# A change to a kernel

A Trainium2 kernel in raw Bass. Each change is traced through the code before it is run; then its result is given, and at the end why.

## The inputs

From the reference program:

~~~python
D_MODEL = 1024
BATCH = 1
SEQ = 1024
DEPTH = 1
ATTN_HEADS = 8
ATTN_KV_GROUPS = 2
HEAD_DIM = 64
IDX_HEADS = 4
IDX_DIM = 64
TOPK_MAX = 256
Q_BLOCK = 128
NUM_BUCKETS = 32
MAX_DISTANCE = 128
HGRN_HEADS = 4
HGRN_DIM = 128
HGRN_CHUNK = 64
CONV_W = 512
CONV_K = 3
D_FF = 4 * D_MODEL
ATTN_W = ATTN_HEADS * HEAD_DIM
KV_W = ATTN_KV_GROUPS * HEAD_DIM
HGRN_W = HGRN_HEADS * HGRN_DIM
N_BRANCH = 3
EPS = 1e-6
SPLITS = (ATTN_W, KV_W, KV_W,
          IDX_HEADS * IDX_DIM, IDX_DIM, IDX_HEADS,
          HGRN_W, HGRN_W, HGRN_W, HGRN_W,
          CONV_W, CONV_W, CONV_W,
          N_BRANCH * D_MODEL)
D_IN_PROJ = sum(SPLITS)
MLA_HEADS = 4
QK_NOPE_DIM = 128
QK_ROPE_DIM = 64
QK_DIM = QK_NOPE_DIM + QK_ROPE_DIM
V_HEAD_DIM = 128
Q_LORA_RANK = 512
KV_LORA_RANK = 256
MLA_WIDTH = MLA_HEADS * V_HEAD_DIM
ROPE_THETA = 10000.0
POOL_WINDOWS = (2, 4, 8, 16)
POOL_GROUPS = len(POOL_WINDOWS)
POOL_WIDTH = D_MODEL - MLA_WIDTH
POOL_GROUP_DIM = POOL_WIDTH // POOL_GROUPS
def setup_inputs(seed=0):
    out = dict(first_inputs(seed))
    for name, value in second_inputs(seed + 1).items():
        if name != "x":
            out[name + "_2"] = value
    return out
def setup_inputs(seed=0):
    import zlib
    import numpy as np
    out = dict(_drawn_inputs(seed))
    spreads = {}
    factors = {'q_norm_g': 8.0,
     'k_norm_g': 8.0,
     'hgrn_norm_g': 8.0,
     'ln_mlp_g': 3.107,
     'q_norm_g_2': 8.0,
     'kv_norm_g_2': 8.0,
     'ln_b_2': 2.87}
    for name, (base, spread) in spreads.items():
        noise = np.random.default_rng([zlib.crc32(name.encode()), seed]).standard_normal(out[name].shape)
        drawn = base * np.exp(spread * noise) if base else spread * noise
        out[name] = __import__('jax').numpy.asarray(drawn.astype(out[name].dtype))
    for name, factor in factors.items():
        out[name] = (out[name] * factor).astype(out[name].dtype)
    return out
~~~

## The kernel

This version passes the check below. Parts that the changes do not touch are left out, as marked.

~~~python
from contextlib import ExitStack
import numpy as np
import concourse.bass as bass
from concourse import mybir
F32 = mybir.dt.float32
F32R = mybir.dt.float32r
I32 = mybir.dt.int32
ACT = mybir.ActivationFunctionType
ALU = mybir.AluOpType
AX = mybir.AxisListType
P = 128
S = 1024
D = 1024
NT = D // P
NB = S // P
# ... lines 16 to 21 left out
HG_HEADS = 4
LEVELS = 7
CONV_T = 4
# ... lines 25 to 33 left out
N_QK, N_CONV, N_HG, N_GATE = 9, 12, 16, 24
# ... lines 35 to 43 left out
FIRST = {}
# ... lines 45 to 58 left out
def shape_constants():
# ... lines 60 to 94 left out
    masks = np.zeros((P, LEVELS + 1, P), np.int32)
    for lv in range(LEVELS):
        m = 64 >> lv
        same = (i[:, None] // (2 * m)) == (i[None, :] // (2 * m))
        masks[:, lv, :] = same & ((i[:, None] // m) % 2 == 0) & ((i[None, :] // m) % 2 == 1)
    masks[:, LEVELS, :] = np.eye(P, dtype=np.int32)
# ... lines 101 to 103 left out
for _name, _w in (("ln_mix", 8), ("ln_mlp", 8), ("hg_norm", 1), ("q_norm", 1), ("k_norm", 1), ("conv", 12),
                  ("pool_scale", 4), ("q_norm_2", 4), ("kv_norm_2", 2), ("ln_g", 8), ("ln_b", 8)):
    SMALL[_name] = (_c, _w)
    _c += _w
N_SMALL = _c
def attention_uses(st, heads):
    uses, n = [("qk", st, 0)], NB * heads
    for i in range(n + 3):
        uses += [("qk", st, i + 1)] * (i + 1 < n)
# ... lines 113 to 123 stand in the diff
def misc_plan():
    uses = [("stat", "x"), "iwT"]
    uses += [("idx", b, h) for b in range(2, NB) for h in range(IDX_HEADS)]
    uses += ["vT"] + [("bias", h) for h in range(HEADS)]
    uses += [key for key in GATE_PHASE if key[0] != "G"]
    uses += attention_uses(0, HEADS)
    uses += ["ss1"]
    uses += [("pool", g) for g in range(4)]
    uses += [("stat", "xq"), ("stat", "xkv"), ("swap", 0), ("swap", 1), ("swap", 2)]
    uses += [("v2T", h) for h in range(MLA_HEADS)]
    uses += attention_uses(1, MLA_HEADS)
    uses += ["mu", ("stat", "var")]
    plan, ready, free = {}, [0, 0], [0, 0]
    for m, key in enumerate(uses):
        s = m % 2
        ready[s] += not (isinstance(key, tuple) and key[0] == "stat")
# ... lines 140 to 142 left out
STATS = [("x", NT)] + [(("qk", j), 1) for j in range(5)] + [(("hg", h), 1) for h in range(HG_HEADS)]
STATS += [("xq", 4), ("xkv", 2), ("var", NT)]
STAT_BASE, STAT_NO = {}, {}
_c = 0
for _i, (_k, _w) in enumerate(STATS):
    STAT_BASE[_k], STAT_NO[_k] = _c, _i
    _c += _w
def build(nc, t):
    with ExitStack() as ctx:
        BASE = 16512
        MISC = misc_plan()
        def sem(name):
            return ctx.enter_context(nc.semaphore(name))
        def at(name, kb, shape, dt=F32):
            return nc.alloc_sbuf_tensor_at(name, shape, dt, offset=BASE + int(kb * 1024))
# ... lines 158 to 165 left out
        V1 = at("V1", 152, [P, NB, P])
# ... lines 167 to 171 left out
        iw = at("iw", 195, [P, NB, IDX_HEADS])
# ... lines 173 to 175 left out
        hmask = at("hmask", 195.5, [P, LEVELS + 1, P], I32)
        rstd = at("rstd", 199.5, [P, S])
        assert 184 * 1024 + N_CST * 4 <= 194.5 * 1024 and N_SMALL * 4 <= 512
        hq = at("hq", 88, [P, 4, S])
        hG = at("hG", 104, [P, S])
        hk = at("hk", 108, [P, S])
        hE = at("hE", 112, [P, 2, S])
        hW = at("hW", 120, [P, 2, S])
        hattn = at("hattn", 128, [P, NB, P])
        hiT = at("hiT", 132, [P, NB, P])
        hkT = at("hkT", 136, [P, NB, P])
# ... lines 187 to 192 stand in the diff
        ysp = at("ysp", 24, [P, 12, 2, S], F32R)
        gates = at("gates", 120, [P, 2, 3, S])
        prod = at("prod", 144, [P, 2, S])
        mixed = at("mixed", 152, [P, NT, S])
        xB = at("xB", 88, [P, NT, S])
        tmpn = at("tmpn", 158, [P, 2, S])
# ... lines 199 to 227 left out
        proj = nc.dram_tensor("proj", (N_CONV + N_HG + N_GATE, P, S), F32, kind="Internal").ap()
        ydram = nc.dram_tensor("ydram", (8, P, S), F32, kind="Internal").ap()
        att_dram = nc.dram_tensor("att_dram", (P, 5 * S), F32, kind="Internal").ap()
        pen_dram = nc.dram_tensor("pen_dram", (P, 4608), F32, kind="Internal").ap()
        skew = nc.dram_tensor("skew", (HEADS, P, 384), F32, kind="Internal")
# ... lines 233 to 241 left out
        spilled = [sem(f"spilled{i}") for i in range(4)]
        squares = sem("squares")
        squares_used = sem("squares_used")
        rstd_ok = sem("rstd_ok")
# ... lines 246 to 257 left out
        toep_in = sem("toep_in")
        parked = sem("parked")
        att_in = sem("att_in")
        pen_in = sem("pen_in")
        gate_ok = sem("gate_ok")
        ss_sq = sem("ss_sq")
# ... lines 264 to 270 stand in the diff
        hk_raw = sem("hk_raw")
        hk_ok = sem("hk_ok")
        expo = sem("expo")
        decay = sem("decay")
        weighted = sem("weighted")
        hfin = sem("hfin")
        l_ok = sem("l_ok")
# ... lines 278 to 301 left out
        def SM(name, j=0):
            a = SMALL[name][0]
            return small[:, a + j:a + j + 1]
        EPSV = C("rope")[:, 1:2]
        LNEPSV = C("rope")[:, 2:3]
        def mpair(key):
            return pair[2 + MISC[key][0]]
        def wait_ready(eng, key):
            s, r, _ = MISC[key]
            eng.wait_ge(ready[s], r)
        def wait_done(eng, key):
            s, _, f = MISC[key]
            eng.wait_ge(free[s], f + 1)
# ... lines 315 to 320 left out
        def F(key):
            return free[MISC[key][0]]
# ... lines 323 to 334 left out
        def _(sp):
            def load_units(name, first, count, kt):
                src = t[name]
                def body(n, par, hn, rel):
                    if isinstance(n, int) and n < 2:
                        pass
                    else:
                        sp.wait_ge(w_split, n - 1)
                    row = src[rel, :, :] if isinstance(rel, int) else \
                        src[bass.ds(rel, 1), :, :].rearrange("a p n -> p (a n)")
                    sp.dma_start(raw[:, par, 0:kt * P], row).then_inc(w_in[par], 16)
                units(sp, first, count, 2, body)
            sp.dma_start(cst[:, :], t["cst"]).then_inc(consts_in, 16)
            sp.dma_start(small[:, :], t["small"]).then_inc(consts_in, 16)
            sp.dma_start(rb[:, :], t["rel_bias"]).then_inc(consts_in, 16)
            sp.dma_start(hmask[:, :, :].rearrange("p a b -> p (a b)"), t["masks"]).then_inc(consts_in, 16)
            for j in range(NT):
                sp.dma_start(X0[:, j, :], t["xT"][j * P:(j + 1) * P, :]).then_inc(x_in[0], 16)
            load_units("w_in", 0, N_IN, 8)
            sp.wait_ge(skew_out, 16 * HEADS)
            sp.wait_ge(y_made, CONV_T + HG_HEADS)
            sp.wait_ge(y_out, 16 * (CONV_T + HG_HEADS))
            sp.dma_start(att[:, 3:8, :].rearrange("p a b -> p (a b)"), att_dram).then_inc(att_in, 16)
            sp.dma_start(pen[:, :], pen_dram).then_inc(pen_in, 16)
            for h in range(HEADS):
                src = bass.AP(skew, h * P * 384 + 127, [[383, P], [1, 256]])
                sp.dma_start(toep[:, h, :], src).then_inc(toep_in, 16)
            for k in range(8):
                if k >= 2:
                    sp.wait_ge(lo_ok, NT + 4 + k - 1)
                sp.dma_start(sq[:, k % 2, :], ydram[k]).then_inc(yin_in[k % 2], 16)
            load_units("w_up", FIRST["up"], N_UP, 4)
            sp.wait_ge(mixed_ok, NT)
            for j in range(NT):
                sp.dma_start(xB[:, j, :], t["xT"][j * P:(j + 1) * P, :]).then_inc(x_in[1], 16)
# ... lines 370 to 375 left out
            for k in range(NT):
                sp.wait_ge(fin_ok, k + 1)
                sp.dma_start(t["outT"][k * P:(k + 1) * P, :], fin[:, k % 2, :]).then_inc(fin_out[k % 2], 16)
            for k in range(2):
                sp.wait_ge(fin_out[k], 16 * (NT // 2))
        @block.gpsimd
        def _(pool):
            def split_units(first, count, kt):
                def body(n, par, hn, rel):
# ... lines 385 to 391 left out
                    nc.gpsimd.tensor_tensor(w_lo[:, par, 0:w], raw[:, par, 0:w],
                                            w_hi[:, par, 0:w].bitcast(F32), ALU.subtract).then_inc(w_split, 1)
# ... lines 394 to 403 left out
        def _(pe):
# ... lines 405 to 434 left out
            def stat(key, name, srcs_n):
                base = STAT_BASE[key]
                wait_room(pe, stat_key(key))
                for k in range(srcs_n):
                    c = base + k
                    pe.wait_ge(squares, c + 1)
# ... lines 441 to 476 left out
            transposes("vT", lambda c: att[:, 8, c * P:(c + 1) * P], NB)
            for h in range(HEADS):
                key = ("bias", h)
                wait_room(pe, key)
                nc.tensor.matmul(mpair(key)[:, 0:384], rb[:, h:h + 1].broadcast_to([BUCKETS, P]),
                                 C("bucket", BUCKETS), start=True, stop=True).then_inc(R(key), 1)
            products(N_QK, N_CONV + N_HG, 8, hA, lA, 4)
            n = N_IN - N_GATE
            for key in GATE_PHASE:
                h = key[1] if len(key) > 1 else None
                if key[0] == "G":
                    product(n, n % 2, n // 2, 8, hA, lA)
                    n += 1
                elif key[:2] == ("stat", "qk"):
                    stat(("qk", key[2]), "mean64", 1)
# ... lines 492 to 498 stand in the diff
                    if lv < LEVELS:
                        pe.wait_ge(weighted, h * (LEVELS + 1) + lv + 1)
                        ks, qs = hW[:, lv % 2, :], hW[:, lv % 2, :]
                    else:
                        pe.wait_ge(hk_ok, h + 1)
                        ks, qs = hk[:, :], hq[:, 0, :]
                    wait_room(pe, key)
                    for c in range(NB):
                        cc = slice(c * P, (c + 1) * P)
                        mm = nc.tensor.matmul(mpair(key)[:, cc], ks[:, cc], qs[:, cc], start=True, stop=True)
                    mm.then_inc(R(key), 1)
                elif key[0] == "kT":
                    pe.wait_ge(weighted, (h + 1) * (LEVELS + 1))
                    transposes(key, lambda c: hW[:, 1, c * P:(c + 1) * P], NB)
                elif key[0] == "dS":
                    wait_done(pe, ("kT", h))
                    wait_done(pe, ("iT", h))
                    wait_room(pe, key)
                    for c in range(NB - 1):
                        mm = nc.tensor.matmul(mpair(key)[:, c * P:(c + 1) * P], hkT[:, c, :], hiT[:, c, :],
                                              start=True, stop=True)
                    mm.then_inc(R(key), 1)
                elif key[0] == "o":
                    wait_done(pe, ("dS", h))
                    wait_done(pe, ("lv", h, LEVELS))
                    wait_done(pe, ("lv", h, LEVELS - 1))
                    pe.wait_ge(hfin, h + 1)
# ... lines 526 to 533 left out
            def attention(st, heads, dv, buf, logits, values, i0, b0):
                N = NB * heads
                def qk(i):
                    key = ("qk", st, i)
                    wait_room(pe, key)
                    logits(i // heads, i % heads, mpair(key)).then_inc(R(key), 1)
# ... lines 540 to 645 left out
            for r in range(3):
                key = ("swap", r)
                src = qr[:, r, :] if r < 2 else kr[:, :]
# ... lines 649 to 681 left out
        def _(act):
            steps = [0]
            def step(ins):
                steps[0] += 1
                ins.then_inc(act_step, 1)
                act.wait_ge(act_step, steps[0])
            def stat(key, srcs, room, eps=EPSV, src_ok=None):
                base = STAT_BASE[key]
                mk = stat_key(key)
                for k, src in enumerate(srcs):
# ... lines 692 to 696 left out
                    nc.scalar.activation(sq[:, c % 2, :], src, ACT.Square).then_inc(squares, 1)
                act.wait_ge(squares_used, base + len(srcs))
                root(mk, room, eps)
            def root(mk, room, eps):
                if room:
                    act.wait_ge(*room)
                nc.scalar.activation(rstd[:, :], mpair(mk)[:, :], ACT.Ln, bias=eps).then_inc(F(mk), 1)
                wait_done(act, mk)
                nc.scalar.activation(rstd[:, :], rstd[:, :], ACT.Exp, scale=-0.5).then_inc(rstd_ok, 1)
# ... lines 706 to 714 left out
            def read_unit(n, par, hn, dst, func):
                act.wait_ge(unit_mm, n + 1)
                nc.scalar.activation(dst, pair[par][:, :], func).then_inc(unit_out[par], 1)
            for n in range(N_QK):
# ... lines 719 to 724 left out
                if n == 2:
                    c = 0
                    for b in range(2, NB):
                        for h in range(IDX_HEADS):
# ... lines 729 to 732 left out
                            nc.scalar.activation(sq[:, c % 2, 0:w], mpair(("idx", b, h))[:, 0:w], ACT.Relu) \
                              .then_inc(F(("idx", b, h)), 1)
                            c += 1
            wait_ready(act, "vT")
            nc.scalar.copy(V1[:, :, :].rearrange("p a b -> p (a b)"), mpair("vT")[:, :]).then_inc(F("vT"), 1)
            act.wait_ge(idx_used, 6 * IDX_HEADS)
            for h in range(HEADS):
# ... lines 740 to 743 left out
                nc.scalar.mul(sq[:, h % 2, 0:384], mpair(key)[:, 0:384], float(HD) ** 0.5).then_inc(F(key), 1)
                wait_done(act, key)
                act.dma_start(skew.ap()[h], sq[:, h % 2, 0:384]).then_inc(skew_out, 16)
            def spill(first, quads, funcs, peel):
                def quad(i, q):
                    for s in range(4):
                        n = first + s
                        a = i * 4 + n
                        rel = i * 4 + (n - N_QK)
                        if q != 0:
                            act.wait_ge(spilled[s], (i + (first - N_QK) // 4) * 16)
# ... lines 755 to 757 left out
                        dst = proj[rel, :, :] if isinstance(rel, int) else \
                            proj[bass.ds(rel, 1), :, :].rearrange("a p n -> p (a n)")
                        act.dma_start(dst, stage[:, s, :]).then_inc(spilled[s], 16)
                if peel:
                    quad(0, 0)
                with act.Fori(int(peel), quads) as i:
                    quad(i, None)
# ... lines 765 to 781 stand in the diff
                if key[0] == "G":
                    s = (n - N_QK) % 4
                    act.wait_ge(spilled[s], 16 * ((n - N_QK) // 4))
                    read_unit(n, n % 2, n // 2, stage[:, s, :], ACT.Copy)
                    act.wait_ge(unit_out[n % 2], n // 2 + 1)
                    act.dma_start(proj[n - N_QK], stage[:, s, :]).then_inc(spilled[s], 16)
                    n += 1
                    gates_read += 1
                    if gates_read == 2:
                        act.wait_ge(rstd_used, 5)
                        act.dma_start(att_dram, att[:, 3:8, :].rearrange("p a b -> p (a b)")) \
                           .then_inc(parked, 16)
                        act.dma_start(pen_dram, pen[:, :]).then_inc(parked, 16)
                        for s in range(4):
# ... lines 796 to 806 stand in the diff
                elif key[0] == "stat":
                    h = key[2]
# ... lines 809 to 831 stand in the diff
                elif key[0] == "kT":
# ... lines 833 to 838 stand in the diff
                N = NB * heads
                for i in range(N + 1):
                    if i < N:
                        w = n_keys(st, i // heads)
                        act.wait_ge(nm_ok, i0 + i + 1)
                        if i >= 2:
                            act.wait_ge(pT_ps, i0 + i - 1)
                        nc.scalar.activation(buf["Pm"][:, i % 2, 0:w], buf["L"][:, i % 2, 0:w], ACT.Exp,
                                             bias=tiny[:, 12 + i % 4:13 + i % 4],
# ... lines 848 to 855 left out
            for b in (NB - 2, NB - 1):
# ... lines 857 to 897 left out
            def high_x(n, par, hn, rel):
                act.wait_ge(unit_out[par], hn + 1)
                dst, src = tile(actA, rel, 0), tile(xB, rel)
                nc.scalar.copy(dst, src).then_inc(hi_ok, 1)
# ... lines 902 to 930 left out
            for h in range(MLA_HEADS):
# ... lines 932 to 935 left out
                nc.scalar.copy(V2[:, :, h * P:(h + 1) * P],
                               mpair(key)[:, :].rearrange("p (a b) -> p a b", b=P)).then_inc(F(key), 1)
# ... lines 938 to 944 left out
        def _(dve):
            steps = [0]
            def step(ins):
                steps[0] += 1
                ins.then_inc(dve_step, 1)
                dve.wait_ge(dve_step, steps[0])
            V = nc.vector
            def low(c, dst, src, hi):
                dve.wait_ge(hi_ok, c + 1)
                V.tensor_tensor(dst, src, hi.bitcast(F32), ALU.subtract).then_inc(lo_ok, 1)
            def norm_split(c0, q0, tiles, gains, tmp, dst):
                for k in range(len(tiles) + 1):
                    if k < len(tiles):
                        if k >= 2:
                            dve.wait_ge(lo_ok, c0 + k - 1)
                        V.scalar_tensor_tensor(tmp[:, k % 2, :], tiles[k], gains[k], rstd[:, :],
                                               ALU.mult, ALU.mult).then_inc(nrm, 1)
# ... lines 962 to 966 left out
            dve.wait_ge(rstd_ok, 1)
            norm_split(0, 0, [X0[:, j, :] for j in range(NT)], [SM("ln_mix", j) for j in range(NT)], tmpn, actA)
            wait_ready(dve, "iwT")
            V.tensor_scalar(iw[:, :, :], mpair("iwT")[:, :].rearrange("p (a b) -> p a b", b=P)[:, :, 64:68],
                            float(IDX_HEADS) ** -0.5 * float(HD) ** -0.5, None, ALU.mult).then_inc(F("iwT"), 1)
# ... lines 972 to 974 left out
            for b in range(2, NB):
                w = P * (b + 1)
                sc = pen[:, off(b):off(b) + w]
                for h in range(IDX_HEADS):
                    wait_done(dve, ("idx", b, h))
                    src = sq[:, c % 2, 0:w]
                    if h == 0:
                        V.tensor_scalar(sc, src, iw[:, b, h:h + 1], None, ALU.mult).then_inc(idx_used, 1)
# ... lines 983 to 988 left out
                step(V.tensor_tensor(sc[:, w - P:w], sc[:, w - P:w], C("causal"), ALU.add))
# ... lines 990 to 993 left out
            for b in range(2, NB):
# ... lines 995 to 1002 left out
                V.tensor_scalar(sc, sc, 2 * FILL, NEG, ALU.is_gt, ALU.mult).then_inc(pen_ok, 1)
            for j in range(5):
                dve.wait_ge(rstd_ok, 2 + j)
                g = SM("q_norm") if j < 4 else SM("k_norm")
                if j == 0:
                    dve.wait_ge(unit_out[0], 5)
                V.scalar_tensor_tensor(att[:, 3 + j, :], att[:, 3 + j, :], g, rstd[:, :],
# ... lines 1010 to 1051 stand in the diff
                                            ALU.min, ALU.subtract))
                dve.wait_ge(hk_raw, h + 1)
# ... lines 1054 to 1064 stand in the diff
                    V.tensor_tensor(wv[:, :, 1, :], v(hq[:, 0, :])[:, :, 1, :], ev[:, :, 1, :], ALU.mult)
                    V.tensor_tensor(wv[:, :, 0, :], v(hk[:, :])[:, :, 0, :], ev[:, :, 0, :],
                                    ALU.mult).then_inc(weighted, 1)
# ... lines 1068 to 1083 stand in the diff
                for c in range(1, NB - 1):
                    ins = V.scalar_tensor_tensor(hS[:, c + 1, :], hS[:, c, :], tiny[:, c:c + 1],
                                                 dS[:, c * P:(c + 1) * P], ALU.mult, ALU.add)
                    if c < NB - 2:
# ... lines 1088 to 1101 stand in the diff
                    if i < N:
                        b, h = i // heads, i % heads
                        w, key = n_keys(st, b), ("qk", st, i)
                        m = mask(b, h)
                        wait_ready(dve, key)
                        if i >= 2:
                            dve.wait_ge(p_ok, i0 + i - 1)
                        V.tensor_tensor_reduce(buf["L"][:, i % 2, 0:w], mpair(key)[:, 0:w], m, scale, -3.0e38,
                                               ALU.add, ALU.max, tiny[:, 8 + i % 4:9 + i % 4]) \
                         .then_inc(F(key), 1)
                        wait_done(dve, key)
                        V.tensor_scalar(tiny[:, 12 + i % 4:13 + i % 4], tiny[:, 8 + i % 4:9 + i % 4], -1.0,
                                        None, ALU.mult).then_inc(nm_ok, 1)
                    if 2 <= i < N + 2:
# ... lines 1116 to 1118 left out
                        step(V.reciprocal(tiny[:, 20 + j % 4:21 + j % 4], tiny[:, 16 + j % 4:17 + j % 4]))
# ... lines 1120 to 1123 left out
                        V.tensor_scalar(buf["O"][:, b % 2, h * dv:(h + 1) * dv], pair[1][:, a:a + dv],
                                        tiny[:, 20 + j % 4:21 + j % 4], None, ALU.mult).then_inc(o_ok, 1)
                    if i >= 4 and (i - 3) % heads == 0:
                        b = (i - 3) // heads - 1
                        key = ("yT", st, b)
                        wait_ready(dve, key)
                        src = mpair(key)[:, 0:HALF].rearrange("p (a b) -> p a b", b=P)
                        write(b, src).then_inc(F(key), 1)
            dve.wait_ge(pen_in, 16)
            attention(0, HEADS, HD, float(HD) ** -0.5, at1, 0, 0,
                      lambda b, h: pen[:, off(b):off(b) + P * (b + 1)],
                      lambda b, src: V.tensor_copy(yT[:, :, b * P:(b + 1) * P], src))
            for b in (NB - 2, NB - 1):
                wait_done(dve, ("yT", 0, b))
            for k in range(12):
                low(NT + k, ysp[:, k, 1, :], yT[:, k, :] if k < 4 else sq[:, k % 2, :], ysp[:, k, 0, :])
            first = FIRST["up"]
            with dve.Fori(0, 4) as i:
                for jj in range(2):
                    mx = mixed[:, bass.ds(i * 2 + jj, 1), :].rearrange("p a n -> p (a n)")
                    for br in range(3):
                        n = first + 3 * jj + br
# ... lines 1146 to 1149 left out
                        dst = mx if br == 0 else prod[:, br - 1, :]
                        V.tensor_tensor(dst, pair[par][:, :], gates[:, jj, br, :], ALU.mult) \
                         .then_inc(unit_out[par], 1)
                        dve.wait_ge(unit_out[par], hn + 1)
                        if br == 1:
                            V.tensor_tensor(mx, mx, prod[:, 0, :], ALU.add).then_inc(mix_step, 1)
                        if br == 2:
                            dve.wait_ge(mix_step, i * 2 + (jj + 1))
                            V.tensor_tensor(mx, mx, prod[:, 1, :], ALU.add).then_inc(mixed_ok, 1)
# ... lines 1159 to 1163 left out
            def add_x(n, par, hn, rel):
                dve.wait_ge(unit_mm, n + 1)
                x = tile(xB, rel)
                V.tensor_tensor(x, pair[par][:, :], x, ALU.add).then_inc(unit_out[par], 1)
            V.memset(prod[:, 1, :], 0.0).then_inc(ss_sum, 1)
            def add_x_square(n, par, hn, rel):
# ... lines 1170 to 1172 left out
                V.tensor_tensor(prod[:, 0, :], x, x, ALU.mult).then_inc(ss_sq, 1)
                dve.wait_ge(ss_sq, rel + 1)
                dve.wait_ge(ss_sum, rel + 1)
                V.tensor_tensor(prod[:, 1, :], prod[:, 1, :], prod[:, 0, :], ALU.add).then_inc(ss_sum, 1)
# ... lines 1177 to 1180 left out
            dve.wait_ge(rstd_ok, 11)
# ... lines 1182 to 1185 left out
            for g in range(N_GROUP):
# ... lines 1187 to 1189 left out
                def split_u(n, par, hn, rel):
                    c = n - (FIRST["mlp"] + 8 * g)
                    dve.wait_ge(relu_ok, c + 1)
                    V.tensor_copy(tile(uB, rel, 0), mt[:, par, :]).then_inc(hfin, 1)
                    dve.wait_ge(hfin, c + (HG_HEADS + 1))
                    V.tensor_tensor(tile(uB, rel, 1), mt[:, par, :], tile(uB, rel, 0).bitcast(F32),
                                    ALU.subtract).then_inc(u_ok, 1)
# ... lines 1197 to 1199 left out
                else:
                    def add_split(n, par, hn, rel):
# ... lines 1202 to 1204 left out
                        V.tensor_tensor(tile(actA, rel, 1), tile(xB, rel), tile(actA, rel, 0).bitcast(F32),
                                        ALU.subtract).then_inc(lo_ok, 1)
                    units(dve, n0 + 8, 8, 2, add_split)
            base += NT
            for g, win in enumerate(POOL_WINDOWS):
# ... lines 1210 to 1213 left out
                src = u2[:, g, :]
                for d in range(g + 1):
                    sh = 1 << d
                    dst = sq[:, d % 2, :]
                    step(V.tensor_copy(dst[:, 0:sh], src[:, 0:sh]))
                    step(V.tensor_tensor(dst[:, sh:S], src[:, sh:S], src[:, 0:S - sh], ALU.add))
                    src = dst
# ... lines 1221 to 1225 left out
                V.tensor_tensor(u2[:, g, 0:16], other, u2[:, g, 0:16], ALU.subtract).then_inc(pooled_ok, 1)
            for g in range(4):
# ... lines 1228 to 1231 left out
                V.scalar_tensor_tensor(gb[:, g, :], mpair(key)[:, :], SM("pool_scale", g), gb[:, g, :],
                                       ALU.mult, ALU.mult).then_inc(F(key), 1)
            dve.wait_ge(rstd_ok, 12)
# ... lines 1235 to 1238 left out
            dve.wait_ge(rstd_ok, 13)
# ... lines 1240 to 1260 left out
            for r in range(3):
# ... lines 1262 to 1264 left out
                V.tensor_tensor(rtmp[:, :], mpair(key)[:, :], cs[:, 1, :], ALU.mult).then_inc(F(key), 1)
                wait_done(dve, key)
                step(V.tensor_tensor(x, x, cs[:, 0, :], ALU.mult))
                V.tensor_tensor(x, x, rtmp[:, :], ALU.add).then_inc(roped, 1)
                dve.wait_ge(roped, r + 1)
            made = [0]
            def mask2(b, h):
                if h == 0:
                    made[0] += 1
                    V.tensor_scalar(pen2[:, b % 2, :], posb[:, :], posqf[:, b:b + 1], NEG,
                                    ALU.is_gt, ALU.mult).then_inc(pen2_ok, 1)
# ... lines 1276 to 1284 left out
            for j in range(NT):
                src = u2[:, j, :] if j < 4 else gb[:, j - 4, :]
                low(base + j, actA[:, 1, j, :], src, actA[:, 0, j, :])
            def add_scaled(n, par, hn, rel):
# ... lines 1289 to 1295 left out
                else:
                    dve.wait_ge(mu_sum, rel)
                    V.tensor_tensor(mu[:, :], mu[:, :], x, ALU.add).then_inc(mu_sum, 1)
# ... lines 1299 to 1304 left out
            V.tensor_copy(mu[:, :], mpair("mu")[:, :]).then_inc(F("mu"), 1)
            wait_done(dve, "mu")
            for j in range(NT):
                ins = V.tensor_tensor(xB[:, j, :], xB[:, j, :], mu[:, :], ALU.subtract)
                ins.then_inc(centred, 1)
            dve.wait_ge(centred, NT)
            dve.wait_ge(rstd_ok, 14)
            for j in range(NT):
# ... lines 1313 to 1316 left out
                V.tensor_scalar(fin[:, j % 2, :], xB[:, j, :], SM("ln_b", j), None, ALU.add).then_inc(fin_ok, 1)
# ... lines 1318 to 1333 left out
def kernel(**inputs):
# ... lines 1335 to 1339 left out
    aq, ak, av, iq, ik, iw, hq, hf, hi, hg, cb, cc, ch, gt = (w[:, cut[i]:cut[i + 1]] for i in range(14))
# ... lines 1341 to 1386 left out
~~~

## The check

Each version is built for the chip and then run in the instruction-level simulator with its race detector on. The run must end, and the outputs must be finite and agree with the reference within bounds. A version can fail by a data race, a semaphore race, a deadlock, NaN or inf, wrong values, a read of memory that it has not written, or a refusal by the build. The simulator fills memory that was never written with NaN and refuses most reads of bytes that still belong to an earlier tile. The race detector takes semaphore waits and drains, with what follows from them, as order. Queue order serves between TensorE's matmuls and transposes, except in the row-tile case below; on another engine it does not order a compute instruction's write after an earlier compute instruction's read, whatever the distance. It also counts as data races, when nothing orders them, two engines on one PSUM bank and 32-partition quadrant, reads included; two matmuls from different row tiles of one tiling mode into one bank and quadrant; and two Pool instructions in which different Q7 cores both read or both write the same 16 partitions, the cores being counted from each operand's start partition. A wait on an engine's compute instruction covers its earlier compute instructions. Most reads of SBUF or PSUM bytes last written under another tensor's name are refused, padding included.

## Change 1, to the kernel above

~~~diff
--- before.py
+++ after.py
@@ -113,11 +113,12 @@
         uses += [("yT", st, (i - 2) // heads - 1)] * (i >= 3 and (i - 2) % heads == 0)
     return uses
 def gate_phase():
-    order = [("G",)] + [("stat", "qk", j) for j in range(5)] + [("G",)] * 7
+    order = [("G",)] + [("stat", "qk", j) for j in range(5)] + [("G",)] * 6 + [("iT", 0)]
     for h in range(HG_HEADS):
-        order += [("iT", h), ("lv", h, 0), ("lv", h, 1), ("G",), ("lv", h, 2), ("lv", h, 3), ("G",)]
+        order += [("lv", h, 0), ("lv", h, 1), ("G",), ("lv", h, 2), ("lv", h, 3), ("G",)]
         order += [("lv", h, 4), ("lv", h, 5), ("G",), ("lv", h, 6), ("lv", h, 7), ("kT", h), ("G",)]
-        order += [("dS", h), ("o", h), ("stat", "hg", h)]
+        order += [("dS", h), ("o", h)] + [("iT", h + 1)] * (h + 1 < HG_HEADS) + [("stat", "hg", h)]
+    order += [("G",)]
     assert order.count(("G",)) == N_GATE
     return order
 GATE_PHASE = gate_phase()
@@ -187,6 +188,9 @@
         hS = at("hS", 140, [P, NB, P])
         hqG = at("hqG", 144, [P, S])
         hy = at("hy", 148, [P, S])
+        cin = at("cin", 88, [P, 3 * CONV_T, S])
+        cu = at("cu", 136, [P, S])
+        cy = at("cy", 140, [P, 2, S])
         at1 = dict(L=at("a_L", 24, [P, 2, S]), Pm=at("a_P", 32, [P, 2, S]), PT=at("a_PT", 40, [P, 2, S]),
                    O=at("a_O", 48, [P, 2, HALF]))
         yT = at("yT", 158, [P, 4, S])
@@ -264,7 +268,10 @@
         ss_sum = sem("ss_sum")
         mu_sum = sem("mu_sum")
         mix_step = sem("mix_step")
-        head_in = sem("head_in")
+        conv_in = [sem(f"conv_in{i}") for i in range(CONV_T)]
+        zi_in = sem("zi_in")
+        q_in = sem("q_in")
+        g_in = sem("g_in")
         y_out = sem("y_out")
         y_made = sem("y_made")
         lsg = sem("lsg")
@@ -492,7 +499,7 @@
                 elif key[0] == "stat":
                     stat(("hg", key[2]), "mean128", 1)
                 elif key[0] == "iT":
-                    pe.wait_ge(head_in, 16 * (CONV_T + h + 1))
+                    pe.wait_ge(zi_in, 16 * (h + 1))
                     transposes(key, lambda c: hq[:, 2, c * P:(c + 1) * P], NB)
                 elif key[0] == "lv":
                     lv = key[2]
@@ -765,17 +772,26 @@
             spill(N_QK, N_CONV // 4, [ACT.Copy] * 4, True)
             spill(N_QK + N_CONV, N_HG // 4, [ACT.Copy] * 3 + [ACT.Silu], False)
             act.wait_ge(skew_out, 16 * HEADS)
-            def load_tiles(j):
-                if j < CONV_T:
-                    src, dst = proj[3 * j:3 * j + 3], hq[:, 0:3, :]
-                else:
-                    a = N_CONV + 4 * (j - CONV_T)
-                    src, dst = proj[a:a + 4], hq[:, :, :]
-                act.dma_start(dst, src.rearrange("a p n -> p a n")).then_inc(head_in, 16)
+            def load_head(h, first, count, landed):
+                a = N_CONV + 4 * h + first
+                act.dma_start(hq[:, first:first + count, :], proj[a:a + count].rearrange("a p n -> p a n")) \
+                   .then_inc(landed, 16)
             def store_y(j):
                 act.wait_ge(y_made, j + 1)
-                k = 4 + j if j < CONV_T else j - CONV_T
-                act.dma_start(ydram[k], hy[:, :]).then_inc(y_out, 16)
+                if j < CONV_T:
+                    act.dma_start(ydram[4 + j], cy[:, j % 2, :]).then_inc(y_out, 16)
+                else:
+                    act.dma_start(ydram[j - CONV_T], hy[:, :]).then_inc(y_out, 16)
+            def before_levels(h):
+                act.wait_ge(zi_in, 16 * (h + 1))
+                step(nc.scalar.activation(hE[:, 1, :], hq[:, 1, :], ACT.Abs))
+                step(nc.scalar.activation(hE[:, 1, :], hE[:, 1, :], ACT.Exp, scale=-1.0))
+                nc.scalar.activation(hE[:, 1, :], hE[:, 1, :], ACT.Ln, bias=1.0).then_inc(lsg, 1)
+                act.wait_ge(hk_raw, h + 1)
+                nc.scalar.activation(hk[:, :], hk[:, :], ACT.Exp, scale=-1.0).then_inc(hk_ok, 1)
+                for lv in range(2):
+                    act.wait_ge(expo, h * (LEVELS + 1) + lv + 1)
+                    nc.scalar.activation(hE[:, lv % 2, :], hE[:, lv % 2, :], ACT.Exp).then_inc(decay, 1)
             n, quads, gates_read = N_IN - N_GATE, (N_CONV + N_HG) // 4, 0
             for key in GATE_PHASE:
                 h = key[1] if len(key) > 1 else None
@@ -796,11 +812,18 @@
                             act.wait_ge(spilled[s], 16 * quads)
                     if gates_read == 3:
                         act.wait_ge(parked, 32)
-                        load_tiles(0)
-                    if 4 <= gates_read <= 8:
-                        store_y(gates_read - 4) if gates_read < 8 else None
-                        if gates_read < 8:
-                            load_tiles(gates_read - 3)
+                        for j in range(CONV_T):
+                            act.dma_start(cin[:, 3 * j:3 * j + 3, :],
+                                          proj[3 * j:3 * j + 3].rearrange("a p n -> p a n")).then_inc(conv_in[j], 16)
+                    if gates_read in (4, 5, 6):
+                        store_y(gates_read - 4)
+                    if gates_read == 5:
+                        load_head(0, 1, 2, zi_in)
+                        load_head(0, 0, 1, q_in)
+                        load_head(0, 3, 1, g_in)
+                    if gates_read == 7:
+                        store_y(CONV_T - 1)
+                        before_levels(0)
                 elif key[:2] == ("stat", "qk"):
                     j = key[2]
                     stat(("qk", j), [att[:, 3 + j, :]], (rstd_used, j) if j else None)
@@ -809,23 +832,23 @@
                     stat(("hg", h), [mpair(("o", h))[:, :]], (rstd_used, 5) if h == 0 else (y_made, CONV_T + h))
                     store_y(CONV_T + h)
                     if h < HG_HEADS - 1:
-                        load_tiles(CONV_T + h + 1)
+                        load_head(h + 1, 3, 1, g_in)
                 elif key[0] == "iT":
-                    act.wait_ge(head_in, 16 * (CONV_T + h + 1))
-                    step(nc.scalar.activation(hE[:, 1, :], hq[:, 1, :], ACT.Abs))
-                    step(nc.scalar.activation(hE[:, 1, :], hE[:, 1, :], ACT.Exp, scale=-1.0))
-                    nc.scalar.activation(hE[:, 1, :], hE[:, 1, :], ACT.Ln, bias=1.0).then_inc(lsg, 1)
                     wait_ready(act, key)
+                    if h:
+                        wait_ready(act, ("o", h - 1))
                     nc.scalar.copy(hiT[:, :, :].rearrange("p a b -> p (a b)"), mpair(key)[:, :]) \
                       .then_inc(F(key), 1)
-                    act.wait_ge(hk_raw, h + 1)
-                    nc.scalar.activation(hk[:, :], hk[:, :], ACT.Exp, scale=-1.0).then_inc(hk_ok, 1)
                 elif key[0] == "lv":
                     lv = key[2]
-                    if lv < LEVELS:
+                    if lv == 2 and h < HG_HEADS - 1:
+                        act.wait_ge(expo, h * (LEVELS + 1) + 1)
+                        wait_ready(act, ("iT", h))
+                        load_head(h + 1, 1, 2, zi_in)
+                    if 2 <= lv < LEVELS:
                         act.wait_ge(expo, h * (LEVELS + 1) + lv + 1)
                         nc.scalar.activation(hE[:, lv % 2, :], hE[:, lv % 2, :], ACT.Exp).then_inc(decay, 1)
-                    else:
+                    elif lv == LEVELS:
                         nc.scalar.activation(hqG[:, :], hG[:, :], ACT.Exp).then_inc(decay, 1)
                         act.wait_ge(expo, (h + 1) * (LEVELS + 1))
                         nc.scalar.activation(hE[:, 1, :], hE[:, 1, :], ACT.Exp).then_inc(decay, 1)
@@ -833,6 +856,11 @@
                     wait_ready(act, key)
                     nc.scalar.copy(hkT[:, :, :].rearrange("p a b -> p (a b)"), mpair(key)[:, :]) \
                       .then_inc(F(key), 1)
+                    if h < HG_HEADS - 1:
+                        act.wait_ge(hfin, h + 1)
+                        wait_ready(act, ("lv", h, LEVELS))
+                        load_head(h + 1, 0, 1, q_in)
+                        before_levels(h + 1)
                 elif key[0] == "o":
                     wait_ready(act, key)
             def attention(st, heads, buf, i0):
@@ -1010,42 +1038,43 @@
                                        ALU.mult, ALU.mult).then_inc(rstd_used, 1)
             dve.wait_ge(pen_ok, 9)
             dve.wait_ge(parked, 32)
+            for j in range(CONV_T):
+                dve.wait_ge(conv_in[j], 16)
+                y = cy[:, j % 2, :]
+                step(V.tensor_tensor(cu[:, :], cin[:, 3 * j, :], cin[:, 3 * j + 1, :], ALU.mult))
+                if j >= 2:
+                    dve.wait_ge(y_out, 16 * (j - 1))
+                step(V.tensor_scalar(y, cu[:, :], SM("conv", 2 * 4 + j), None, ALU.mult))
+                for d in (1, 2):
+                    step(V.scalar_tensor_tensor(y[:, d:S], cu[:, 0:S - d], SM("conv", (2 - d) * 4 + j),
+                                                y[:, d:S], ALU.mult, ALU.add))
+                V.tensor_tensor(y, y, cin[:, 3 * j + 2, :], ALU.mult).then_inc(y_made, 1)
+                dve.wait_ge(y_made, j + 1)
             step(V.memset(hattn[:, :, :], 0.0))
-            for j in range(CONV_T):
-                dve.wait_ge(head_in, 16 * (j + 1))
-                step(V.tensor_tensor(hG[:, :], hq[:, 0, :], hq[:, 1, :], ALU.mult))
-                step(V.tensor_scalar(hk[:, :], hG[:, :], SM("conv", 2 * 4 + j), None, ALU.mult))
-                for d in (1, 2):
-                    step(V.scalar_tensor_tensor(hk[:, d:S], hG[:, 0:S - d], SM("conv", (2 - d) * 4 + j),
-                                                hk[:, d:S], ALU.mult, ALU.add))
-                if j:
-                    dve.wait_ge(y_out, 16 * j)
-                V.tensor_tensor(hy[:, :], hk[:, :], hq[:, 2, :], ALU.mult).then_inc(y_made, 1)
-            for h in range(HG_HEADS):
-                e0 = h * (LEVELS + 1)
-                def exponents(lv):
-                    dst = hE[:, lv % 2, :]
-                    if lv < LEVELS:
-                        m = 64 >> lv
-                        gv = hG[:, :].rearrange("p (n x m) -> p n x m", x=2, m=m)
-                        dv = dst.rearrange("p (n x m) -> p n x m", x=2, m=m)
-                        mid = gv[:, :, 0, m - 1:m].broadcast_to([P, S // (2 * m), m])
-                        V.tensor_tensor(dv[:, :, 1, :], gv[:, :, 1, :], mid, ALU.subtract)
-                        V.tensor_tensor(dv[:, :, 0, :], mid, gv[:, :, 0, :], ALU.subtract).then_inc(expo, 1)
-                    else:
-                        gv = hG[:, :].rearrange("p (n m) -> p n m", m=P)
-                        V.tensor_tensor(dst.rearrange("p (n m) -> p n m", m=P),
-                                        gv[:, :, P - 1:P].broadcast_to([P, NB, P]), gv,
-                                        ALU.subtract).then_inc(expo, 1)
-                def keep(lv):
-                    key = ("lv", h, lv)
-                    wait_ready(dve, key)
-                    if lv:
-                        wait_done(dve, ("lv", h, lv - 1))
-                    V.copy_predicated(hattn[:, :, :],
-                                      hmask[:, lv:lv + 1, :].broadcast_to([P, NB, P]),
-                                      mpair(key)[:, :].rearrange("p (a b) -> p a b", b=P)).then_inc(F(key), 1)
+            def exponents(lv):
+                dst = hE[:, lv % 2, :]
+                if lv < LEVELS:
+                    m = 64 >> lv
+                    gv = hG[:, :].rearrange("p (n x m) -> p n x m", x=2, m=m)
+                    dv = dst.rearrange("p (n x m) -> p n x m", x=2, m=m)
+                    mid = gv[:, :, 0, m - 1:m].broadcast_to([P, S // (2 * m), m])
+                    V.tensor_tensor(dv[:, :, 1, :], gv[:, :, 1, :], mid, ALU.subtract)
+                    V.tensor_tensor(dv[:, :, 0, :], mid, gv[:, :, 0, :], ALU.subtract).then_inc(expo, 1)
+                else:
+                    gv = hG[:, :].rearrange("p (n m) -> p n m", m=P)
+                    V.tensor_tensor(dst.rearrange("p (n m) -> p n m", m=P),
+                                    gv[:, :, P - 1:P].broadcast_to([P, NB, P]), gv,
+                                    ALU.subtract).then_inc(expo, 1)
+            def keep(h, lv):
+                key = ("lv", h, lv)
+                wait_ready(dve, key)
+                if lv:
+                    wait_done(dve, ("lv", h, lv - 1))
+                V.copy_predicated(hattn[:, :, :], hmask[:, lv:lv + 1, :].broadcast_to([P, NB, P]),
+                                  mpair(key)[:, :].rearrange("p (a b) -> p a b", b=P)).then_inc(F(key), 1)
+            def before_levels(h):
                 dve.wait_ge(lsg, h + 1)
+                dve.wait_ge(zi_in, 16 * (h + 1))
                 V.scalar_tensor_tensor(hk[:, :], hq[:, 1, :], 0.0, hE[:, 1, :], ALU.max, ALU.add) \
                  .then_inc(hk_raw, 1)
                 step(V.scalar_tensor_tensor(hE[:, 0, :], hq[:, 1, :], 0.0, hE[:, 1, :],
@@ -1054,11 +1083,28 @@
                 step(V.tensor_tensor_scan(hG[:, :], C("reset"), hE[:, 0, :], 0.0, ALU.mult, ALU.add))
                 exponents(0)
                 exponents(1)
+            def finish(h):
+                key = ("o", h)
+                wait_ready(dve, key)
+                dve.wait_ge(squares, STAT_BASE[("hg", h)] + 1)
+                dve.wait_ge(y_out, 16 * (CONV_T + h))
+                dve.wait_ge(g_in, 16 * (h + 1))
+                V.scalar_tensor_tensor(hy[:, :], mpair(key)[:, :], SM("hg_norm"), hq[:, 3, :],
+                                       ALU.mult, ALU.mult).then_inc(F(key), 1)
+                wait_done(dve, key)
+                dve.wait_ge(rstd_ok, 7 + h)
+                V.tensor_tensor(hy[:, :], hy[:, :], rstd[:, :], ALU.mult).then_inc(y_made, 1)
+            before_levels(0)
+            for h in range(HG_HEADS):
+                e0 = h * (LEVELS + 1)
                 dve.wait_ge(hk_ok, h + 1)
+                dve.wait_ge(q_in, 16 * (h + 1))
                 for lv in range(LEVELS):
                     dve.wait_ge(decay, h * (LEVELS + 2) + lv + 1)
                     if lv >= 2:
                         wait_ready(dve, ("lv", h, lv - 2))
+                    elif h:
+                        wait_ready(dve, ("lv", h - 1, LEVELS - 1) if lv == 0 else ("kT", h - 1))
                     m = 64 >> lv
                     v = lambda a: a.rearrange("p (n x m) -> p n x m", x=2, m=m)
                     wv, ev = v(hW[:, lv % 2, :]), v(hE[:, lv % 2, :])
@@ -1068,16 +1114,21 @@
                     if lv + 2 <= LEVELS:
                         dve.wait_ge(weighted, e0 + lv + 1)
                         exponents(lv + 2)
+                    if lv == 1 and h:
+                        finish(h - 1)
                     if lv >= 1:
-                        keep(lv - 1)
+                        keep(h, lv - 1)
                 dve.wait_ge(decay, h * (LEVELS + 2) + LEVELS + 1)
                 step(V.tensor_copy(tiny[:, 0:8], hqG[:, P - 1:S:P]))
                 V.tensor_tensor(hqG[:, :], hqG[:, :], hq[:, 0, :], ALU.mult).then_inc(hfin, 1)
                 dve.wait_ge(decay, (h + 1) * (LEVELS + 2))
                 wait_ready(dve, ("lv", h, LEVELS - 2))
                 V.tensor_tensor(hW[:, 1, :], hk[:, :], hE[:, 1, :], ALU.mult).then_inc(weighted, 1)
-                keep(LEVELS - 1)
-                keep(LEVELS)
+                keep(h, LEVELS - 1)
+                keep(h, LEVELS)
+                if h + 1 < HG_HEADS:
+                    dve.wait_ge(weighted, e0 + LEVELS + 1)
+                    before_levels(h + 1)
                 wait_ready(dve, ("dS", h))
                 dS = mpair(("dS", h))
                 step(V.tensor_copy(hS[:, 1, :], dS[:, 0:P]))
@@ -1088,14 +1139,7 @@
                         step(ins)
                     else:
                         ins.then_inc(F(("dS", h)), 1)
-                wait_ready(dve, ("o", h))
-                dve.wait_ge(squares, STAT_BASE[("hg", h)] + 1)
-                dve.wait_ge(y_out, 16 * (CONV_T + h))
-                V.scalar_tensor_tensor(hy[:, :], mpair(("o", h))[:, :], SM("hg_norm"), hq[:, 3, :],
-                                       ALU.mult, ALU.mult).then_inc(F(("o", h)), 1)
-                wait_done(dve, ("o", h))
-                dve.wait_ge(rstd_ok, 7 + h)
-                V.tensor_tensor(hy[:, :], hy[:, :], rstd[:, :], ALU.mult).then_inc(y_made, 1)
+            finish(HG_HEADS - 1)
             def attention(st, heads, dv, scale, buf, i0, b0, mask, write):
                 N = NB * heads
                 for i in range(N + 4):
~~~

### Trace

1. Hunks in order.
 - gate_phase: one "G" moves to the end and "iT" h+1 sits between ("o", h) and ("stat", "hg", h). MISC slots are renumbered.
 - Buffers: cin 88..136 KiB, cu 136..140, cy 140..148.
 - Semaphores: head_in becomes conv_in[4], zi_in, q_in, g_in.
 - PE: iT waits zi_in.
 - ACT: load_head, store_y from cy or hy, before_levels; new dispatch at gates_read 3 to 7; load points at stat, lv 2 and kT.
 - DVE: conv loop on cin/cu/cy, exponents/keep hoisted, before_levels, finish moved to lv == 1 of the next head.

2. Count of "G": 1 + 6 + 4*4 + 1 = 24 = N_GATE, so the assert holds. Gates 2..7 follow the qk stats, then iT 0. The events at gates_read 3, 4, 5, 6 and 7 all precede head 0.

3. Are the bytes under cin free at gates_read 3? cin is loaded after `act.wait_ge(parked, 32)`. The parking was issued after `rstd_used` 5, and those DVE instructions follow the pen work. The PE's vT read of att was waited for by ACT. The base offsets of att, pen and stage are in lines left out, but the old h-buffers already covered 88..152 in this phase. No fault is visible here.

4. Does load_head(0) overwrite live cin? hq is 88..104, while cin j=0 is 88..100 and j=1 is 100..112. At gates_read 5, `store_y(1)` first waits y_made 2, which both convolutions' last reads precede. The memset of hattn (128..132, inside cin j=3) follows `dve.wait_ge(y_made, 4)`. Both uses are ordered.

5. conv_in[j] each receives one DMA, so `wait_ge(conv_in[j], 16)` has one source. zi_in: head h+1 is issued at lv 2 of head h, after before_levels(h) waited 16*(h+1). q_in: issued after hfin h+1, which follows DVE's own q_in wait. g_in: issued after store_y's y_made, which follows finish(h)'s wait on g_in. Each of these three has at most one DMA in flight.

6. Who increments y_out, and what is in flight at its waits? The removed lines were `if j: dve.wait_ge(y_out, 16 * j)` before each y, so store j could start only after store j-1 had landed. Now `if j >= 2: dve.wait_ge(y_out, 16 * (j - 1))`.
 By hand:
 - j=0: DVE writes cy[0]; y_made 1. ACT at gate 4 issues store 0 (+16).
 - j=1: no y_out wait. DVE writes cy[1]; y_made 2. ACT at gate 5 issues store 1 (+16), with no wait on y_out.
 - j=2: DVE waits y_out >= 16, meaning store 0, to reuse cy[0].
 Is store 1's increment ordered after that wait? Store 1 needs only y_made 2, which DVE posts before the j=2 wait, so it is not. Is store 0 complete before store 1? Both are on the ACT queue, but the Trainium skill's DMA page says completion is not FIFO per issuing engine, and that two in-flight DMAs sharing one semaphore can let a partial count pass before the earlier one has landed. Increments of store 1 can therefore meet the wait at 16 while store 0 still reads cy[0].
 - j=3: the wait at 32 is exposed the same way to stores 0, 1 and 2; store 2 needs only y_made 3.
 This is a wait that different increments can meet.

7. Do later y_out waits share it? finish(h) waits 16*(4+h), the total of all stores issued so far; store 4+h needs finish(h)'s own y_made. Those are exact. SP waits for the full 128.

8. Does anything hold hS and hqG (140..148) until stores 2 and 3 have read cy? store_y(3) is issued at gates_read 7 and reads cy[1] = 144..148. ACT's next write there is `activation(hqG[:, :], hG[:, :], ACT.Exp)` at lv 7 of head 0. ACT has no y_out wait. DVE's first one after the convolutions is in `finish(0)`, reached at lv 1 of head 1. DVE also writes hS[:, 1, :], inside cy[0], before finish(0). The store's read and the hqG write are therefore unordered too: a data race on every schedule, though in practice far apart in time and later than step 6.

9. Level buffers across heads.
 - hE[:, 1, :]: ACT's Abs for h+1 comes after kT ready, which follows the last `weighted`.
 - hk: rewritten after lsg, and ACT had waited ("lv", h, LEVELS).
 - hW[0] waits lv 6; hW[1] waits kT.
 - hiT waits ("o", h-1) ready.
 - hq[1:3] waits expo and iT ready; hq[0] waits hfin and lv 7.
 - hattn is rewritten by keep(h+1, 0) only after finish(h) waited for o.
 - hq[3] reloads after y_made.
 All of these are closed.

10. Could the new order deadlock? For h < HG_HEADS - 1, PE blocks at ("stat", "hg", h) until finish(h) frees o's slot. Before finish(h), DVE needs kT h, lv 6 of h, decay for levels 0 and 1 of h+1 (ACT's kT branch) and q_in (issued in that branch). The last dS copy, which frees iT h+1's slot, comes first and needs before_levels(h+1), whose lsg comes from that branch. PE has issued kT by then. squares come from ACT's stat branch, after its iT copy of h+1. That copy needs only iT and o ready. No cycle appears.

11. Operands: cin, cu, cy and hy are SBUF fp32. finish has one PSUM tensor input. The writes y[:, d:S] are stepped with semaphore waits. All are legal.

12. Weighing. Two faults stand: y_out shared by stores in flight (waits at j=2 and j=3), and cy overlaid by hqG and hS without a y_out wait. The first is met earlier, in the convolution loop, and its wait is ambiguous by construction, so the forecast is a semaphore race, with a data race on 140..148 KiB as the alternative report.

Verdict before the run: it fails with a semaphore race (chance of passing: 4 in 100).

### Result

The version failed with a semaphore race.

~~~text
SemaphoreRace: DVE (I-10740) waits for semaphore $149 y_out >= 16, which can be met by Activation (I-8512) (incremented it to 16) and also by Activation (I-8519) (incremented it to 32): on hardware the wait may pass after either.
~~~

## Trying a fix

Step 6 found this fault: DVE's wait for y_out >= 16 at j=2 meets store 0 (I-8512) and store 1 (I-8519), both issued by Activation. Step 8 gives its neighbour, store 3 against hqG. A repair has to chain the convolution stores, and hold hqG and hS until y_out reaches 64.

~~~diff
--- before.py
+++ after.py
@@ -780,4 +780,6 @@
                 act.wait_ge(y_made, j + 1)
                 if j < CONV_T:
+                    if j:
+                        act.wait_ge(y_out, 16 * j)
                     act.dma_start(ydram[4 + j], cy[:, j % 2, :]).then_inc(y_out, 16)
                 else:
@@ -850,4 +852,6 @@
                         nc.scalar.activation(hE[:, lv % 2, :], hE[:, lv % 2, :], ACT.Exp).then_inc(decay, 1)
                     elif lv == LEVELS:
+                        if h == 0:
+                            act.wait_ge(y_out, 16 * CONV_T)
                         nc.scalar.activation(hqG[:, :], hG[:, :], ACT.Exp).then_inc(decay, 1)
                         act.wait_ge(expo, (h + 1) * (LEVELS + 1))
~~~

Store j now starts after y_out reaches 16*j, so each later increment follows those that DVE's waits at 16 and 32 count. At head 0 all four stores have landed before hqG is written, and DVE's wait on that decay carries the order to hS. Both new waits count only stores already issued by Activation, so no cycle arises. What remains is a second fault hidden in the reordered heads or in left-out lines. Chance of passing: 82 in 100.

The patched version failed with a data race.

~~~text
RaceCondition: Single-core race (core 0)
WRITE(yT_87) without proper synchronization with prior op READ(stage_59) that updates spilled3 to 208, but this WRITE only waited on spilled3 >= 192. The prior op is SDMA packets on HWDGE queue of Activation (qActDynamicHW) engines 0,1,2,3,4,5,6,7,8,9,10,11,12,13,14,15 (#86 on engine 0).
Prior Instruction I-8805 : ACT DMACopy wait:S[unit_out0]>=31 out=[dt.float32@proj_set+6684672:[[1024, 128], [1, 1024]]] in=[dt.float32@stage_59_set+3072:[[4096, 128], [1, 1024]]] queue=qActDynamicHW mode=Copy oob_is_err=True cce_op=AluOpType.bypass single_packet=False ant_dge_precooked=True  update:S[spilled3]+=16
Current Instruction I-11321 : DVE TensorCopy wait:S[ready0]>=49 out=[dt.float32@yT_87_set:[[4096, 128], [1024, 4], [1, 128]]] in=[dt.float32@pair2_set:[[1024, 128], [1, 512]]]  update:S[free0]++1
~~~

### A second try, on top of the first

The run shows the first fault gone; another that it hid now shows. I-8805 stores proj row 51 (6684672 / 131072), the last of 52 units, from stage slot 3 and raises spilled3 to 208. I-11321 then writes yT, whose bytes overlap stage, with only 192 known: that is ACT's wait before refilling the slot. Change 1 set this off with `order += [("G",)]`. Before it, that store preceded store_y(7) on Activation's queue, so, likely, SP's y_out wait also covered the stage read by ring order; now the store comes after store_y(7). A repair can wait for 208. SP's wait block serves, since att_in, pen_in and the toeplitz loads follow it and DVE waits for pen_in before attention. All four slots end at 16 * 13.

~~~diff
--- before.py
+++ after.py
@@ -362,4 +362,6 @@
             sp.wait_ge(y_made, CONV_T + HG_HEADS)
             sp.wait_ge(y_out, 16 * (CONV_T + HG_HEADS))
+            for s in range(4):
+                sp.wait_ge(spilled[s], 16 * ((N_CONV + N_HG + N_GATE) // 4))
             sp.dma_start(att[:, 3:8, :].rearrange("p a b -> p (a b)"), att_dram).then_inc(att_in, 16)
             sp.dma_start(pen[:, :], pen_dram).then_inc(pen_in, 16)
~~~

DVE reaches yT only after pen_in, whose DMA SP issues once every slot of stage has reached 208, so the last stage read is complete. The count is the total of 13 stores per slot, so no other increment can meet it. The last gate unit needs no load that SP issues after this wait, hence no cycle. The remaining risk lies in left-out uses of stage or the PSUM pair freed by the late unit. Chance of passing: 84 in 100.

The patched version passed the check.

The pass bears out that the last store's read of `stage` was not ordered before the write of `yT`; the patched version was not run on a chip. The patch cures all three faults but adds more order than needed: ACT waits for the previous convolution store before it issues the next, so two can no longer overlap. SP's waits on slots 0 to 2 go beyond the message, which names slot 3. That ring order protected `stage` earlier was marked likely. No run tested the `hqG` hunk alone. The first try said that a repair has to chain the convolution stores and hold `hS`; neither is so. One semaphore per slot of `cy` would also end the first fault. `hS` was already held: DVE's `before_levels(1)` waits for `zi_in` at 32 before `hS` is first written, and Activation issues that load after stores 2 and 3, so ring order puts their reads of `cy` before it lands.

## Why change 1 failed

The deciding rule is on the DMA page of the Trainium skill: completion is not FIFO per issuing engine, and two DMAs in flight on one semaphore can fill a count early. Before the change, `if j: dve.wait_ge(y_out, 16 * j)` before each y kept one store in flight. A chip can otherwise overwrite `cy` under store 0 and store wrong values; not run.

The second run adds another rule. Within one ring a later packet's write comes after an earlier packet's read, so a wait for a later store's full count can also cover an earlier store's read, where the two use the same rings. It covers nothing issued after it. The last gate unit's store was moved behind the last y store, and from then on the wait on `y_out` did not cover its read of `stage`; a wait for that store, or for a DMA issued after it on the same rings, was needed.

The trace in hindsight. The forecast was right about the first report. Step 6 decided it, and it holds: it ran j=0 to j=2 and showed that store 1 needs "only y_made 2".

Step 8 is right about `hqG` but wrong to count `hS` as unheld, and step 12 repeats this. The stores from `cy[0]`, which `hS` overlays, were issued before head 1's `zi_in` load, and DVE waits for that load in `before_levels(1)` before it writes `hS`.

Step 12 counted two faults, and there was a third. Step 1 noted that one "G" moves to the end, but no step asked which wait covers that unit's store out of `stage`. The second run reported it.

The exposure at j=3 and the fault of step 8, `hqG` over `cy[1]` while store 3 may still read it, were not reported by any run. The patched version has neither: ACT chains the stores, and at `lv == LEVELS` with `h == 0` it waits `y_out` for `16 * CONV_T`, that is 64, before writing `hqG`.

To carry over. When a change turns a single output buffer into two and lets a second store start before the first is waited for, list which stores can be in flight at each wait on their semaphore. An increment that a wait does not count is safe when it is ordered after the wait, or after the increments that the wait counts. Where it is ordered after neither, use one semaphore per slot, or let the issuer wait for the earlier stores before the later one. When a change moves a store later, look for the wait that used to cover its read.
